# A change to a kernel

A Trainium2 kernel in raw Bass. Each change is traced through the code before it is run; then its result is given, and at the end why.

## The inputs

From the reference program:

~~~python
D_MODEL = 1024
BATCH = 1
SEQ = 256
DEPTH = 2
N_A_LAYERS = DEPTH // 2
N_B_LAYERS = DEPTH - N_A_LAYERS
N_DENSE = (DEPTH + 1) // 2
N_MOE = DEPTH // 2
D_RNN = D_MODEL
N_LRU_BLOCKS = 8
LRU_BW = D_RNN // N_LRU_BLOCKS
CONV_W = 4
LRU_C = 8.0
N_HEADS = 16
HEAD_DIM = 64
D_ATTN = N_HEADS * HEAD_DIM
Q_BLOCK = 128
D_FF = 2816
N_EXPERTS = 8
TOP_K = 2
D_EXP = 3584
EPS = 1e-6
kernel_name = "yoco_rglru_fox_moe_hybrid"
_drawn_inputs = setup_inputs
def setup_inputs(seed: int = 0) -> dict:
    key = jax.random.key(seed)
    ks = jax.random.split(key, 24)
    f32 = jnp.float32
    def nrm(k, shape, fan_in):
        return jax.random.normal(k, shape, f32) * (fan_in ** -0.5)
    x = jax.random.normal(ks[0], (BATCH, SEQ, D_MODEL), f32)
    norm_g = 1.0 + 0.02 * jax.random.normal(ks[1], (DEPTH, 2, D_MODEL), f32)
    lru_w_in = nrm(ks[2], (N_A_LAYERS, D_MODEL, 2 * D_RNN), D_MODEL)
    lru_conv_w = nrm(ks[3], (N_A_LAYERS, CONV_W, D_RNN), CONV_W)
    lru_conv_b = 0.02 * jax.random.normal(ks[4], (N_A_LAYERS, D_RNN), f32)
    lru_gate_w = nrm(ks[5], (N_A_LAYERS, 2, N_LRU_BLOCKS, LRU_BW, LRU_BW), LRU_BW)
    lru_gate_b = 0.1 * jax.random.normal(ks[6], (N_A_LAYERS, 2, D_RNN), f32)
    u = jax.random.uniform(ks[7], (N_A_LAYERS, D_RNN), f32, minval=0.9, maxval=0.999)
    s = u ** (1.0 / LRU_C)
    lru_lambda = jnp.log(s) - jnp.log1p(-s)
    lru_w_out = nrm(ks[8], (N_A_LAYERS, D_RNN, D_MODEL), D_RNN)
    kv_norm_g = 1.0 + 0.02 * jax.random.normal(ks[9], (D_MODEL,), f32)
    w_kvf = nrm(ks[10], (D_MODEL, 2 * D_ATTN + N_HEADS), D_MODEL)
    b_f = 3.0 + 0.5 * jax.random.normal(ks[11], (N_HEADS,), f32)
    fox_w_qg = nrm(ks[12], (N_B_LAYERS, D_MODEL, 2 * D_ATTN), D_MODEL)
    fox_w_o = nrm(ks[13], (N_B_LAYERS, D_ATTN, D_MODEL), D_ATTN)
    mlp_w_gu = nrm(ks[14], (N_DENSE, D_MODEL, 2 * D_FF), D_MODEL)
    mlp_w_down = nrm(ks[15], (N_DENSE, D_FF, D_MODEL), D_FF)
    moe_router = nrm(ks[16], (N_MOE, D_MODEL, N_EXPERTS), D_MODEL)
    moe_w_gu = nrm(ks[17], (N_MOE, N_EXPERTS, D_MODEL, 2 * D_EXP), D_MODEL)
    moe_w_down = nrm(ks[18], (N_MOE, N_EXPERTS, D_EXP, D_MODEL), D_EXP)
    final_norm_g = 1.0 + 0.02 * jax.random.normal(ks[19], (D_MODEL,), f32)
    return {"x": x, "norm_g": norm_g, "lru_w_in": lru_w_in, "lru_conv_w": lru_conv_w,
            "lru_conv_b": lru_conv_b, "lru_gate_w": lru_gate_w, "lru_gate_b": lru_gate_b,
            "lru_lambda": lru_lambda, "lru_w_out": lru_w_out, "kv_norm_g": kv_norm_g,
            "w_kvf": w_kvf, "b_f": b_f, "fox_w_qg": fox_w_qg, "fox_w_o": fox_w_o,
            "mlp_w_gu": mlp_w_gu, "mlp_w_down": mlp_w_down, "moe_router": moe_router,
            "moe_w_gu": moe_w_gu, "moe_w_down": moe_w_down, "final_norm_g": final_norm_g}
def setup_inputs(seed=0):
    import zlib
    import numpy as np
    out = dict(_drawn_inputs(seed))
    spreads = {}
    factors = {'kv_norm_g': 3.728, 'final_norm_g': 2.83}
    for name, (base, spread) in spreads.items():
        noise = np.random.default_rng([zlib.crc32(name.encode()), seed]).standard_normal(out[name].shape)
        drawn = base * np.exp(spread * noise) if base else spread * noise
        out[name] = __import__('jax').numpy.asarray(drawn.astype(out[name].dtype))
    for name, factor in factors.items():
        out[name] = (out[name] * factor).astype(out[name].dtype)
    return out
~~~

## The kernel

This version passes the check below. Parts that the changes do not touch are left out, as marked.

~~~python
from contextlib import ExitStack
import concourse.bass as bass
from concourse import mybir
P = 128
D = 1024
T = 256
NT = T // P
KD = D // P
NHEADS = 16
HD = D // NHEADS
D_FF = 2816
D_EXP = 3584
NE = 8
# ... lines 14 to 21 left out
HALF = D // 2
# ... lines 23 to 33 left out
CAP = 96
NG = CAP // 32
ROUNDS = 3
# ... lines 37 to 42 left out
WIDTH = 3 * (N0 + N1)
SHORT = 64
BY_COUNT = (0, 1, 4, 5, 3, 6, 7, 2)
PAD = 16
R_NORM, R_KVN, R_CB, R_CW, R_GB, R_LAM, R_END = 0, 32, 40, 48, 80, 96, 104
def yoco_kernel(nc, x_in, norm_g, lru_w_in, lru_conv_w, lru_conv_b, lru_gate_w, lru_gate_b, lru_lambda,
# ... lines 49 to 51 left out
    ALU, ACT, AX = mybir.AluOpType, mybir.ActivationFunctionType, mybir.AxisListType
    ctx = ExitStack()
    with ctx:
        def sb(name, shape, dt=f32, into=ctx):
            return into.enter_context(nc.sbuf_tensor(name, shape, dt))
        def sem(name):
            return ctx.enter_context(nc.semaphore(name))
        sb("pad_to_256_bytes", [P, 32])
        with ExitStack() as dense:
# ... lines 61 to 64 left out
            alt_parts = sb("alt_parts", [P, KD * 2 * T], f32r, dense)
        ring = sb("ring", [P, RING])
        hT = sb("hT", [P, WIDTH])
        y_sb = sb("y_sb", [P, D])
        sel_f = sb("sel_f", [P, NT, P])
        sb("pad_alt", [P, 384 - NT * P])
# ... lines 71 to 76 stand in the diff
        upto = sb("upto", [P, P])
        before = sb("before", [P, P])
        mask2 = sb("mask2", [P, 2 * P])
        iota = sb("iota", [P, P])
        rows = sb("rows", [P, P])
# ... lines 82 to 109 left out
        slot_n = sb("slot_n", [P, 1])
# ... lines 111 to 113 left out
        place = sb("place", [P, 2, 2, T])
# ... lines 115 to 134 left out
        with ExitStack() as att:
            k_T = sb("k_T", [P, KD, T], f32, att)
            q_T = sb("q_T", [P, KD, T], f32, att)
            v_sb = sb("v_sb", [P, NT, D], f32, att)
# ... lines 139 to 143 left out
        with ExitStack() as side:
# ... lines 145 to 149 left out
        with ExitStack() as ffn:
            hid_hi = sb("hid_hi", [P, 2, 512], f32r, ffn)
            hid_lo = sb("hid_lo", [P, 2, 512], f32r, ffn)
            silu = sb("silu", [P, WIDE], f32, ffn)
            hid = sb("hid", [P, WIDE], f32, ffn)
        with ExitStack() as moe:
            silu_e = sb("silu_e", [P, WIDTH], f32, moe)
# ... lines 157 to 169 stand in the diff
            sb("to_w_T", [P, WIDTH + NT * CAP - NT * D], f32, entry)
            sel = sb("sel", [P, NT + 1, CAP], f32, entry)
        with ExitStack() as last:
            y_hi = sb("y_hi", [P, D], f32r, last)
            y_lo = sb("y_lo", [P, D], f32r, last)
            sb("hid_e_and_sel_n", [P, 2 * WIDTH - 2 * D + NT * CAP], f32, last)
# ... lines 176 to 180 left out
        tok_ps = banks2[3][:, 0:NG * T]
# ... lines 182 to 186 left out
        bank = [banks2[i // 2][:, (i % 2) * 512:(i % 2 + 1) * 512] for i in range(8)]
        raw_full = [sem(f"raw_full{i}") for i in range(RAW)]
        hi_done, lo_done, unit_used = sem("hi_done"), sem("lo_done"), sem("unit_used")
        x0_loaded, x1_loaded, rows_loaded, bf_loaded, gatew_loaded = (sem(n) for n in ("x0_loaded", "x1_loaded", "rows_loaded", "bf_loaded", "gatew_loaded"))
        first_hi, first_lo, rstd0_ready, msq0_ready = sem("first_hi"), sem("first_lo"), sem("rstd0_ready"), sem("msq0_ready")
        smallw_loaded, gfin_loaded, stored = (sem(n) for n in ("smallw_loaded", "gfin_loaded", "stored"))
        blank, consts = sem("blank"), sem("consts")
        rows_T, cols_ready = sem("rows_T"), sem("cols_ready")
        small_hi, small_lo = sem("small_hi"), sem("small_lo")
        lam_abs, lam_exp = sem("lam_abs"), sem("lam_exp")
        sq_act, rstd_ready, xs_ready = (sem(n) for n in ("sq_act", "rstd_ready", "xs_ready"))
        ms_ready, rms_ready, xs_act_ready, w_part, d_part, hT_done = (sem(n) for n in ("ms_ready", "rms_ready", "xs_act_ready", "w_part", "d_part", "hT_done"))
        norm_T, act_hi_done, act_lo_done = sem("norm_T"), sem("act_hi_done"), sem("act_lo_done")
        link_v = sem("link_v")
        tap_ready, xc_ready, gates_done, half_ready = (sem(n) for n in ("tap_ready", "xc_ready", "gates_done", "half_ready"))
        sig_done, loga_ready, decay_done, bx_done, sqrt_done, gelu_done = (sem(n) for n in ("sig_done", "loga_ready", "decay_done", "bx_done", "sqrt_done", "gelu_done"))
        yl_ready, alt_hi_done, alt_lo_done, x_added = (sem(n) for n in ("yl_ready", "alt_hi_done", "alt_lo_done", "x_added"))
        silu_done, h_done, hid_hi_done, hid_lo_done = (sem(n) for n in ("silu_done", "h_done", "hid_hi_done", "hid_lo_done"))
        gate_copied, gate_added, up_half, up_copied, up_added, low_copied = (sem(n) for n in ("gate_copied", "gate_added", "up_half", "up_copied", "up_added", "low_copied"))
        f_done, f_abs, f_exp, c_blank, c_ready, c_hi_done, c_lo_done, c_sel_ready = (sem(n) for n in ("f_done", "f_abs", "f_exp", "c_blank", "c_ready", "c_hi_done", "c_lo_done", "c_sel_ready"))
        k_ready, v_ready, q_ready, tg_ready = (sem(n) for n in ("k_ready", "v_ready", "q_ready", "tg_ready"))
        s_done, s_ready, p_exp, p_norm, pt_done, pt_ready, pv_done, o_ready, g_done = (sem(n) for n in ("s_done", "s_ready", "p_exp", "p_norm", "pt_done", "pt_ready", "pv_done", "o_ready", "g_done"))
        logits_done, o_part, v1_ready, e_ready, mask_ready, rank_done, njobs_ready = (sem(n) for n in ("logits_done", "o_part", "v1_ready", "e_ready", "mask_ready", "rank_done", "njobs_ready"))
        src_ready, ranks_read, counts_read = sem("src_ready"), sem("ranks_read"), sem("counts_read")
# ... lines 211 to 217 stand in the diff
        down_0_full = [sem(f"down_0_full{i}") for i in range(2)]
        part_done = sem("part_done")
        x_final, out_ready, y_half, sq4_act, sq4_dve, ms4_ready = (sem(n) for n in ("x_final", "out_ready", "y_half", "sq4_act", "sq4_dve", "ms4_ready"))
        def cols256(w, c):
            return w.rearrange("(k p) n -> p k n", p=P)[:, :, bass.ds(c * 256, 256)]
        def square(w, col_half, k_half):
            return w.rearrange("(k p) n -> p k n", p=P)[:, 4 * k_half:4 * k_half + 4, HALF * col_half:HALF * col_half + HALF]
# ... lines 225 to 255 left out
        def down_fill(j, u, last=False):
# ... lines 257 to 263 left out
        def _(sp):
# ... lines 265 to 303 left out
            def step(j, e, e_next):
                for k in range(KD):
                    sp.wait_ge(unit_used, used_in(j, k - 7))
                    gate(j + 1, e_next, k)
                of_ring = 6 if isinstance(j, int) and j == 0 else 7
                for u in range(of_ring):
                    sp.wait_ge(unit_used, used_in(j, u + 2))
                    down(j, e, u)
                for k in range(KD):
                    sp.wait_ge(unit_used, used_in(j, 9 + min(k, of_ring - 1)))
                    up(j + 1, e_next, k)
            def keep_half(rr):
                into = (down_0[:], xs[:].rearrange("p t d -> p (t d)"))[rr]
                sp.dma_start(into, e_dn[0][:, 6, 2 * D * rr:2 * D * rr + 2 * D]).then_inc(down_0_full[rr], 16)
# ... lines 318 to 361 left out
        def _(pool):
# ... lines 363 to 382 left out
            g.iota(slot_n[:], [[1, 1]], base=0, channel_multiplier=1,
                   allow_small_or_imprecise_dtypes=True).then_inc(slots_ready, 1)
            for t, ready in enumerate((rstd0_ready, rstd_ready)):
                pool.wait_ge(sq_act, t + 1)
                g.tensor_scalar(msq[:, 0, t:t + 1], ss[:, 0, t:t + 1], 1.0 / D, EPS, ALU.mult, ALU.add).then_inc(msq0_ready, 1)
# ... lines 388 to 390 left out
            pool.dma_start(wf_raw[:], w_kvf.rearrange("(k p) n -> p k n", p=P)[:, :, 2 * D:]).then_inc(smallw_loaded, 16)
# ... lines 392 to 437 left out
        def _(act):
            a = nc.scalar
            def split_hi(u, n=0):
# ... lines 441 to 443 left out
                a.activation(split_of(u)[0][:, :], raw[:, u % RAW, :], ACT.Copy).then_inc(hi_done, 1)
            def squares(t):
                a.activation(xs[:, t, :], x[:, t, :], ACT.Square, accum_out=ss[:, 0, t:t + 1]).then_inc(sq_act, 1)
            def norm_hi(gain, hi):
                for c in range(KD):
                    if c % 2 == 0:
                        act.wait_ge(norm_T, c // 2 + 1)
                    a.activation(hi[:, c, :], bank[c // 2][:, (c % 2) * T:(c % 2 + 1) * T], ACT.Copy,
                                 scale=cols[:, gain + c:gain + c + 1]).then_inc(act_hi_done, 1)
            def block_hi(n, t, gain, hi):
                for c in range(KD):
# ... lines 455 to 457 left out
                    a.activation(hi[:, c, t * P:(t + 1) * P], bank[4 + c // 2][:, lo:lo + P], ACT.Copy,
                                 scale=cols[:, gain + c:gain + c + 1]).then_inc(act_hi_done, 1)
# ... lines 460 to 474 left out
            a.activation(by_chunk_half(w_hi[:, 0, :], 0), by_chunk_half(raw[:, 0, :], 0), ACT.Copy).then_inc(first_hi, 1)
            act.wait_ge(cols_ready, 1)
            norm_hi(R_NORM, act_hi)
            a.activation(by_chunk_half(w_hi[:, 0, :], 1), by_chunk_half(raw[:, 0, :], 1), ACT.Copy).then_inc(hi_done, 1)
            split_hi(1)
            act.wait_ge(lam_abs, 1)
            a.activation(lam_s[:, 1, :], lam_s[:, 0, :], ACT.Exp, scale=-1.0).then_inc(lam_exp, 1)
# ... lines 482 to 488 left out
            def gate_tanhs(j):
                act.wait_ge(half_ready, 1)
                for c in (2 * j, 2 * j + 1):
# ... lines 492 to 494 left out
                    a.activation(th[:, c, :], bank[c % 4][:, 0:T], ACT.Tanh, scale=0.5, bias=half_gb[:, c:c + 1]).then_inc(sig_done, 1)
                    a.activation(i_sb[:, j % 2, c % 2, :], bank[c % 4][:, T:2 * T], ACT.Tanh, scale=0.5,
                                 bias=half_gb[:, KD + c:KD + c + 1]).then_inc(sig_done, 1)
            def decays(h):
                part = slice(4 * h, 4 * h + 4)
                act.wait_ge(loga_ready, h + 1)
                a.activation(decay[:, part, :], th[:, part, :], ACT.Exp, scale=-2.0).then_inc(decay_done, 1)
                act.wait_ge(decay_done, 2 * h + 1)
                a.activation(th[:, part, :], th[:, part, :], ACT.Tanh).then_inc(decay_done, 1)
            def half_sqrt(h):
                part = slice(4 * h, 4 * h + 4)
                act.wait_ge(decay_done, 2 * h + 2)
                a.activation(th[:, part, :], th[:, part, :], ACT.Sqrt, scale=0.25).then_inc(sqrt_done, 1)
# ... lines 508 to 511 left out
            def gated_hi(c):
                act.wait_ge(yl_ready, c + 1)
                a.activation(alt_hi[:, 2 * c:2 * c + 2, :], gelu[:, 2 * c:2 * c + 2, :], ACT.Copy).then_inc(alt_hi_done, 1)
# ... lines 515 to 544 left out
            a.activation(wf_hi[:], wf_raw[:], ACT.Copy).then_inc(small_hi, 1)
# ... lines 546 to 553 left out
            def gate_copy(u_gate, n):
                act.wait_ge(unit_used, units(u_gate, n) + 1)
                a.activation(gate_sum, gate_parts[:, :, 1, :], ACT.Copy).then_inc(gate_copied, 1)
# ... lines 557 to 560 left out
            def ff_hid(u_up, n, p, m):
                for f in range(2):
# ... lines 563 to 566 left out
                    a.activation(up_sum[:, f, :], up_parts[:, f, 1, :], ACT.Copy).then_inc(up_copied, 1)
                    act.wait_ge(h_done, 2 * p + f)
                    a.activation(hid_hi[:, m % 2, f * T:(f + 1) * T], hid[:, f * T:(f + 1) * T], ACT.Copy).then_inc(hid_hi_done, 1)
# ... lines 570 to 573 left out
            a.activation(hid_hi[:, 0, :].rearrange("p (k n) -> p k n", k=2), first_hid_T, ACT.Copy).then_inc(hid_hi_done, 1)
# ... lines 575 to 599 left out
            for k in range(1, 13):
                if k == 2:
                    act.wait_ge(act_lo_done, 5 * KD)
                    for c in range(KD):
                        a.activation(act_hi[:, c, :], bank[4 + c // 2][:, (c % 2) * T:(c % 2 + 1) * T], ACT.Copy,
                                     scale=cols[:, R_NORM + 2 * KD + c:R_NORM + 2 * KD + c + 1]).then_inc(act_hi_done, 1)
                if k == 12:
                    exps(0)
                if k == 5:
                    act.wait_ge(f_abs, 1)
                    a.activation(f_s[:, 2, :], f_s[:, 1, :], ACT.Exp, scale=-1.0).then_inc(f_exp, 1)
                if k == 9:
                    act.wait_ge(c_ready, 1)
                    act.wait_ge(c_blank, 1)
                    for row in (0, 64):
                        a.activation(c_neg[row:row + NHEADS, :], f_s[:, 0, :], ACT.Copy, scale=-1.0).then_inc(c_hi_done, 1)
                if k in (2, 4):
                    half = (k - 2) // 2
                    act.wait_ge(unit_used, U_V + k)
                    for t in range(NT):
                        a.activation(v_sb[:, t, HALF * half:HALF * half + HALF], bank[2 * half + t][:], ACT.Copy).then_inc(v_ready, 1)
                if 5 <= k <= 8:
                    act.wait_ge(unit_used, U_V + k)
                    a.activation(k_T[:, 2 * (k - 5):2 * (k - 5) + 2, :], unit_parts[(k - 5) % 2][:, :, 1, :],
                                 ACT.Copy).then_inc(low_copied, 1)
                if 9 <= k <= 11:
                    act.wait_ge(unit_used, U_V + k)
                    a.activation(q_T[:, 2 * (k - 9):2 * (k - 9) + 2, :], unit_parts[(k - 9) % 2][:, :, 1, :],
                                 ACT.Copy, scale=HD ** -0.5).then_inc(low_copied, 1)
                if k == 12:
                    act.wait_ge(unit_used, U_V + k)
                    a.activation(q_T[:, 6:8, :], bank[7][:].rearrange("p (c n) -> p c n", c=2), ACT.Copy, scale=HD ** -0.5).then_inc(q_ready, 1)
                if k < 12:
                    split_hi(U_V + k + LEAD)
            def probs_T(i):
# ... lines 635 to 637 left out
                a.activation(prob_T[:], banks2[1][:].rearrange("p (e n) -> p e n", e=2)[:, :, 0:3 * P], ACT.Copy).then_inc(pt_ready, 1)
            def out_gate(i):
# ... lines 640 to 643 left out
                a.activation(tg[:, i, :], bank[6 + i % 2][:, 0:T], ACT.Tanh, scale=0.5).then_inc(tg_ready, 1)
            def heads_hi(i):
                act.wait_ge(o_ready, i + 1)
                a.activation(alt_hi[:, i, :], q_T[:, i, :], ACT.Copy, scale=0.5).then_inc(alt_hi_done, 1)
# ... lines 648 to 663 left out
            def copy_xT(t, half):
                act.wait_ge(xT_done, 2 * t + half + 1)
                a.activation(x_T[:, 4 * half:4 * half + 4, t * P:(t + 1) * P], bank[6 + t][:].rearrange("p (c n) -> p c n", c=4),
                             ACT.Copy).then_inc(xT_copied, 1)
            def source(t):
                act.wait_ge(rstd3_ready, t + 1)
                a.activation(x_rs[:, t, :], x[:, t, :], ACT.Copy, scale=rstd3[:, t:t + 1]).then_inc(src_ready, 1)
# ... lines 671 to 676 left out
            for c in (0, 1, 4, 5):
                act.wait_ge(gathered, c // 2 + 1)
                a.activation(tokT[:, :, c, :], bank[4 + c // 2][:, (c % 2) * CAP:(c % 2 + 1) * CAP].rearrange("p (g m) -> p g m", g=NG), ACT.Copy,
                             scale=cols[:, R_NORM + 3 * KD + c:R_NORM + 3 * KD + c + 1]).then_inc(tok_act, 1)
            def expert_silu(j, short=False):
                act.wait_ge(part_done, 4 * j + 1)
                a.activation(silu_e[:, AB0:AB1], ab0_ps, ACT.Silu).then_inc(e_silu, 1)
                if short:
# ... lines 685 to 687 left out
                a.activation(silu_e[:, AB1:C0].rearrange("p (b n) -> p b n", b=2), ab1_ps, ACT.Silu).then_inc(e_silu, 2 if short else 1)
                if not short:
                    act.wait_ge(unit_used, gate_used(j))
                    a.activation(silu_e[:, C0:WIDTH], c_ps, ACT.Silu).then_inc(e_silu, 1)
            def copy_y(j, short=False):
                act.wait_ge(unit_used, used_in(j, 15))
                for half in range(2):
                    last = a.activation(y_sb[0:64, HALF * half:HALF * half + HALF], y_ab_ps[64 * half:64 * half + 64, :], ACT.Copy)
# ... lines 696 to 701 stand in the diff
                act.wait_ge(v1_ready, 1)
                for t in range(NT):
                    a.activation(route[:, 5, t, :], route[:, 0, t, :], ACT.Exp, bias=rcol[:, 0, t:t + 1]).then_inc(e_ready, 1)
            exponentials()
            a.activation(scrap[:], ident[:, 0:1], ACT.Silu)
            expert_silu(0)
            act.wait_ge(njobs_ready, 1)
# ... lines 709 to 727 stand in the diff
            for n, (t, half) in enumerate(((0, 0), (1, 0), (0, 1))):
                w = slice(HALF * half, HALF * half + HALF)
                act.wait_ge(x_final, n + 1)
                a.activation(xs[:, t, w], x[:, t, w], ACT.Square, scale=1.0 / 32, accum_out=ms4[:, half, t:t + 1]).then_inc(sq4_act, 1)
        @block.vector
        def _(dve):
# ... lines 734 to 739 left out
            def split_lo(u, n=0):
                dve.wait_ge(hi_done, units(u, n) + 1)
                v.tensor_tensor(split_of(u)[1][:, :], raw[:, u % RAW, :], split_of(u)[0][:, :].bitcast(f32),
                                ALU.subtract).then_inc(lo_done, 1)
            def norm_lo(before, gain, hi, lo, first_bank=0, chunks=range(KD)):
                for c in chunks:
                    if c % 2 == 0:
                        dve.wait_ge(act_hi_done, before + c + 2)
                    v.scalar_tensor_tensor(out=lo[:, c, :], in0=bank[first_bank + c // 2][:, (c % 2) * T:(c % 2 + 1) * T],
                                           scalar=cols[:, gain + c:gain + c + 1], in1=hi[:, c, :].bitcast(f32),
                                           op0=ALU.mult, op1=ALU.subtract).then_inc(act_lo_done, 1)
            def block_lo(n, t, gain, hi, lo, chunks=range(KD)):
                for c in chunks:
# ... lines 753 to 755 left out
                    v.scalar_tensor_tensor(out=lo[:, c, t * P:(t + 1) * P], in0=bank[4 + c // 2][:, at:at + P],
                                           scalar=cols[:, gain + c:gain + c + 1], in1=hi[:, c, t * P:(t + 1) * P].bitcast(f32),
                                           op0=ALU.mult, op1=ALU.subtract).then_inc(act_lo_done, 1)
# ... lines 759 to 776 left out
            def block1_scale(n):
                dve.wait_ge(rms_ready, 2 * n)
                v.tensor_scalar(xs[:, 1, 0:HALF], x[:, 1, 0:HALF], rstd[:, n, 1:2], None, ALU.mult).then_inc(xs_ready, 1)
# ... lines 780 to 809 left out
            v.tensor_tensor(*first_unit(0), ALU.subtract).then_inc(first_lo, 1)
            norm_lo(0, R_NORM, act_hi, act_lo)
            dve.wait_ge(hi_done, 1)
            v.tensor_tensor(*first_unit(1), ALU.subtract).then_inc(lo_done, 1)
# ... lines 814 to 819 left out
            def gated_lo(c):
                part = slice(2 * c, 2 * c + 2)
                dve.wait_ge(alt_hi_done, c + 1)
                v.tensor_tensor(alt_lo[:, part, :], gelu[:, part, :], alt_hi[:, part, :].bitcast(f32), ALU.subtract).then_inc(alt_lo_done, 1)
# ... lines 824 to 913 left out
            def ff_hid(p, m):
                for f in range(2):
# ... lines 916 to 924 left out
                    v.tensor_tensor(hid_lo[:, m % 2, part], hid[:, part], hid_hi[:, m % 2, part].bitcast(f32),
                                    ALU.subtract).then_inc(hid_lo_done, 1)
# ... lines 927 to 932 left out
            v.tensor_tensor(hid_lo[:, 0, :].rearrange("p (k n) -> p k n", k=2), first_hid_T,
                            hid_hi[:, 0, :].bitcast(f32).rearrange("p (k n) -> p k n", k=2), ALU.subtract).then_inc(hid_lo_done, 1)
# ... lines 935 to 951 left out
            v.tensor_tensor(wf_lo[:], wf_raw[:], wf_hi[:].bitcast(f32), ALU.subtract).then_inc(small_lo, 1)
# ... lines 953 to 987 left out
            for k in range(1, 12):
# ... lines 989 to 1013 left out
                if k == 10:
                    dve.wait_ge(c_hi_done, 2)
                    for row in (32, 96):
                        v.scalar_tensor_tensor(out=c_neg[row:row + NHEADS, :], in0=f_s[:, 0, :], scalar=-1.0,
                                               in1=c_neg[0:NHEADS, :].bitcast(f32), op0=ALU.mult, op1=ALU.subtract).then_inc(c_lo_done, 1)
# ... lines 1019 to 1047 left out
            def heads_lo(i):
                dve.wait_ge(alt_hi_done, 4 + i + 1)
                v.scalar_tensor_tensor(out=alt_lo[:, i, :], in0=q_T[:, i, :], scalar=0.5, in1=alt_hi[:, i, :].bitcast(f32),
                                       op0=ALU.mult, op1=ALU.subtract).then_inc(alt_lo_done, 1)
# ... lines 1052 to 1085 left out
            def first_expert(t):
                dve.wait_ge(rank_done, t + 1)
                link(v.tensor_tensor(slot0[:, t:t + 1], route[:, OFF, t, 0:1], rank_ps[t][:, 0:1], ALU.add))
                v.tensor_scalar(sel[:, 2 * t, :], iota[:, 0:CAP], slot0[:, t:t + 1], None, ALU.is_equal).then_inc(sel_built, 1)
# ... lines 1090 to 1171 left out
            def expert_products(j, short=False):
# ... lines 1173 to 1175 left out
                for part, (at, n, ps) in enumerate(((AB0, N0, bank[0:2]), (AB1, N1, bank[2:4]), (C0, N0, bank[4:5]), (C1, N1, bank[5:6]))):
                    if short and part >= 2:
                        continue
                    if part == (1 if short else 2):
# ... lines 1180 to 1185 left out
                    if part != 2:
                        last.then_inc(e_h, 2 if short and part else 1)
            def expert_transposes(j, short=False):
                dve.wait_ge(e_h, 3 * j + 3)
                n = C0 if short else WIDTH
                v.transpose(hT[:, 0:n], hid_e[:, 0:n]).then_inc(e_hT, 1)
            def copy_y(j):
                dve.wait_ge(y_free_a, j + 1)
                for half in range(2):
# ... lines 1195 to 1201 stand in the diff
            def transpose_tokens(j, half):
                if half == 0:
                    dve.wait_ge(tok_gathered, j)
                else:
                    dve.wait_ge(unit_used, used_in(j - 1, 0))
                of_chunks = lambda tile: tile.rearrange("p (g c) -> p g c", g=NG)[:, :, 4 * 32 * half:4 * 32 * half + 4 * 32]
                v.transpose(of_chunks(tokT[:].rearrange("p g k m -> p (g k m)")), of_chunks(tok_ps)).then_inc(tok_dve, 1)
            def job_selection(j, rows_of):
                v.tensor_scalar(row_n[:], rows_of, -float(CAP), None, ALU.add).then_inc(sel_n_built, 1)
                dve.wait_ge(sel_n_built, 3 * j - 2)
                for t in range(NT):
                    last = v.tensor_scalar(sel_n[:, t, :], iota[:, 0:CAP], row_n[:, 0, t:t + 1], None, ALU.is_equal)
                last.then_inc(sel_n_built, 1)
                dve.wait_ge(sel_n_built, 3 * j - 1)
                for t in range(NT):
                    last = v.scalar_tensor_tensor(out=sel_n[:, t, :], in0=iota[:, 0:CAP], scalar=row_n[:, 1, t:t + 1], in1=sel_n[:, t, :],
                                                  op0=ALU.is_equal, op1=ALU.add)
                last.then_inc(sel_n_built, 1)
            def place_by_column():
                expert_gates()
                of_rows = lambda n: gain_bc[:, n * HALF:n * HALF + HALF].rearrange("p (c t m) -> p c t m", c=2, t=NT)
                for n, of_token in enumerate((row_f[:, 0, :, :], gate_t[:])):
                    for c in range(2):
                        for t in range(NT):
                            last = v.tensor_scalar(of_rows(n)[:, c, t, :], ident[:], of_token[:, c, t:t + 1], None, ALU.mult)
                last.then_inc(diag_built, 1)
            def copy_places():
# ... lines 1229 to 1242 stand in the diff
                expert_products(j, short)
                if ahead:
                    transpose_tokens(j + 1, 1)
                expert_transposes(j, short)
                if ahead >= 2:
                    job_selection(j + 2, row_n[:])
                if ahead == 3:
                    copy_places()
                    dve.wait_ge(place_ready, 1)
                    dve.wait_ge(slots_ready, 1)
                if ahead:
                    weights_by_slot(j)
            def last_selection():
                for t in range(NT):
                    for at in (0, SHORT):
                        last = v.tensor_scalar(sel_f[:, t, at:at + SHORT], iota[:, 0:SHORT], slot_l[:, t:t + 1], None, ALU.is_equal)
                last.then_inc(sell_built, 1)
            def expert_gates():
# ... lines 1261 to 1263 left out
                link(v.tensor_reduce(rcol[:, 3, :], both(GATE), AX.X, ALU.add))
# ... lines 1265 to 1273 left out
                link(v.tensor_reduce(gate_l[:], both(GATE), AX.X, ALU.add))
                link(v.tensor_tensor(gate_l[:], gate_l[:], rcol[:, 1, :], ALU.mult))
            v.tensor_copy(route[:, EQ, 1, :], rank_ps[1]).then_inc(ranks_read, 1)
            for c in (2, 3, 6, 7):
                dve.wait_ge(gathered, c // 2 + 1)
                v.tensor_scalar(tokT[:, :, c, :], bank[4 + c // 2][:, (c % 2) * CAP:(c % 2 + 1) * CAP].rearrange("p (g m) -> p g m", g=NG), cols[:, R_NORM + 3 * KD + c:R_NORM + 3 * KD + c + 1],
# ... lines 1280 to 1286 left out
            dve.wait_ge(rows_ready, 1)
            job_selection(1, row_f[:, 0, :, :])
            place_by_column()
            expert_hid(0, ahead=3)
            dve.wait_ge(njobs_ready, 1)
            middle = dve.value_load(rounds[0:1, 0:1], min_val=1, max_val=NE * (ROUNDS - 1) + 1)
# ... lines 1293 to 1299 stand in the diff
                add_y(i + 2)
                expert_hid(i + 3)
# ... lines 1302 to 1308 stand in the diff
            expert_hid(middle + 5, ahead=1)
            copy_y(middle + 5)
            add_y(middle + 5)
            expert_hid(middle + 6, short=True, ahead=0)
            dve.wait_ge(sell_T, 1)
            v.tensor_copy(sel_T[:], bank[4][:, 0:T]).then_inc(selT_ready, 1)
            dve.wait_ge(y_added, 2 * (middle + 6))
            def last_y_lo(half):
                w = slice(HALF * half, HALF * half + HALF)
                dve.wait_ge(yhi_done, half + 1)
                v.tensor_tensor(y_lo[:, w], y_half_ps[half], y_hi[:, w].bitcast(f32), ALU.subtract).then_inc(ylo_done, 1)
            def add_last(t, half):
                w = slice(HALF * half, HALF * half + HALF)
# ... lines 1322 to 1344 left out
        def _(pe):
            t_ = nc.tensor
# ... lines 1347 to 1431 left out
            t_.transpose(bank[7][:, 0:R_END], rows[0:R_END, :], ident[0:R_END, 0:R_END]).then_inc(rows_T, 1)
# ... lines 1433 to 1632 left out
            def rank_of_block0():
                transpose_half(1, 0)
                pe.wait_ge(mask_ready, 1)
                t_.matmul(bank[0][:, 0:NE], before[:], m0, start=True, stop=True).then_inc(rank_done, 1)
# ... lines 1637 to 1663 left out
            t_.matmul(bank[2][:, 0:NE], before[:], m1, start=False, stop=True).then_inc(rank_done, 1)
            t_.matmul(bank[3][:, 0:NE], ones[:, 0:P], m0, start=True, stop=False)
            t_.matmul(bank[3][:, 0:NE], ones[:, 0:P], m1, start=False, stop=True).then_inc(total_done, 1)
# ... lines 1667 to 1672 left out
            def wide_unit(fill, k, short=False, before=None):
# ... lines 1674 to 1677 left out
                for part in range(2 if short else 3):
# ... lines 1679 to 1686 left out
                    elif k == KD - 1:
                        last.then_inc(part_done, 2 if short else 1)
# ... lines 1689 to 1733 left out
            def gather_tokens(j, short=False):
                pe.wait_ge(sel_n_built, 3 * j)
                pe.wait_ge(xsg_ready, NT)
                for g in range(SHORT // 32 if short else NG):
                    for t in range(NT):
                        for q in range(4):
                            last = t_.matmul(tok_ps[32 * q:32 * q + 32, T * g:T * g + T], sel_n[:, t, 32 * g:32 * g + 32],
                                             xs_g[:, t, T * q:T * q + T], start=t == 0, stop=t == NT - 1)
                last.then_inc(tok_gathered, 1)
# ... lines 1743 to 1757 stand in the diff
                    if first and k == 5:
                        spread_places()
                    wide_unit(gate_fill(j + 1, k), k, next_short, (lambda part: pe.wait_ge(e_h, 3 * j + part + 1)) if k == 0 else None)
                if first:
                    pe.wait_ge(place_ready, 1)
                pe.wait_ge(e_hT, j + 1)
# ... lines 1764 to 1778 stand in the diff
            def last_job(j):
                pe.wait_ge(y_added, 2 * j)
                pe.wait_ge(e_hT, j + 1)
                for u in range(6):
                    if u == 2:
                        pe.wait_ge(e_h, 3 * j + 3)
                        pe.wait_ge(sell_built, 1)
                        for t in range(NT):
                            last = t_.transpose(bank[4][:, t * P:(t + 1) * P], sel_f[:, t, :], ident[:])
# ... lines 1788 to 1797 left out
            for k in range(KD):
                pe.wait_ge((tok_act, tok_dve)[k // 2 % 2], 2 * (k // 4) + k % 2 + 1)
                wide_unit(gate_fill(0, k), k, False, first_waits if k == 0 else None)
            for k in range(KD):
                if k == 4:
                    gather_tokens(1, True)
# ... lines 1804 to 1817 stand in the diff
                pe.wait_ge(yhi_done, half + 1)
                pe.wait_ge(selT_ready, 1)
                for t in range(NT):
                    t_.matmul(bank[2 * t + half], sel_T[:, t * P:(t + 1) * P], y_hi[:, w], start=True, stop=False)
                pe.wait_ge(ylo_done, half + 1)
                for t in range(NT):
                    t_.matmul(bank[2 * t + half], sel_T[:, t * P:(t + 1) * P], y_lo[:, w], start=False, stop=True).then_inc(scattered, 1)
# ... lines 1825 to 1827 left out
def kernel(**inputs):
# ... lines 1829 to 1837 left out
    out = nc.dram_tensor("out_0", (1, T, D), mybir.dt.float32, kind="ExternalOutput").ap()
# ... lines 1839 to 1841 left out
~~~

## The check

Each version is built for the chip and then run in the instruction-level simulator with its race detector on. The run must end, and the outputs must be finite and agree with the reference within bounds. A version can fail by a data race, a semaphore race, a deadlock, NaN or inf, wrong values, a read of memory that it has not written, or a refusal by the build. The simulator fills memory that was never written with NaN and refuses most reads of bytes that still belong to an earlier tile.

## Change 1, to the kernel above

~~~diff
--- before.py
+++ after.py
@@ -71,6 +71,8 @@
         act_hi, act_lo, alt_hi, alt_lo = (tile[:].rearrange("p (k h n) -> p k h n", k=KD, h=2)[:, :, h, :]
                                           for tile in (act_parts, alt_parts) for h in range(2))
         x = sb("x", [P, NT, D])
+        with ExitStack() as placed:
+            y_parts = sb("y_parts", [P, 2, D], f32r, placed)
         xs = sb("xs", [P, NT, D])
         ident = sb("ident", [P, P])
         ones = sb("ones", [P, T])
@@ -157,13 +159,17 @@
             hid_e = sb("hid_e", [P, WIDTH], f32, moe)
             sel_n = sb("sel_n", [P, NT, CAP], f32, moe)
             w_T = sb("w_T", [P, 2, T], f32, moe)
-            sb("pad_w_T", [P, NG * T - NT * CAP - 2 * T], f32, moe)
+            slot_gate = sb("slot_gate", [P, 1], f32, moe)
+            sb("pad_w_T", [P, NG * T - NT * CAP - 2 * T - 8], f32, moe)
             down_0 = sb("down_0", [P, 2 * D], f32, moe)
             gain_bc = sb("gain_bc", [P, D], f32, moe)
             xs_g = sb("xs_g", [P, NT, D], f32, moe)
             yc_part = sb("yc_part", [P, 512], f32, moe)
             sb("pad_yc", [P, 64], f32, moe)
             tokT = sb("tokT", [P, NG, KD, 32], f32, moe)
+        with ExitStack() as picked:
+            sb("to_gain", [P, 2 * WIDTH + NG * T + 2 * D], f32, picked)
+            slot_of = sb("slot_of", [P, T], f32r, picked)
         with ExitStack() as entry:
             sb("router_and_heads", [P, WIDTH], f32, entry)
             x_rs = sb("x_rs", [P, NT, D], f32, entry)
@@ -211,7 +217,7 @@
         sq3_dve, rstd3_ready, xT_done, xT_copied, total_done, ranks_copied, pool_link = (sem(n) for n in ("sq3_dve", "rstd3_ready", "xT_done", "xT_copied", "total_done", "ranks_copied", "pool_link"))
         sel_built, sel_blank, gathered, tok_act, tok_dve = (sem(n) for n in ("sel_built", "sel_blank", "gathered", "tok_act", "tok_dve"))
         gmoe_loaded, xsg_ready, rows_ready = (sem(n) for n in ("gmoe_loaded", "xsg_ready", "rows_ready"))
-        tok_gathered, sel_n_built, y_free_a, y_free_d, y_placed, y_added, w_built, slots_ready, diag_built, place_done, place_ready = (sem(n) for n in ("tok_gathered", "sel_n_built", "y_free_a", "y_free_d", "y_placed", "y_added", "w_built", "slots_ready", "diag_built", "place_done", "place_ready"))
+        tok_gathered, sel_n_built, y_free_a, y_free_d, y_placed, y_added, w_built, y_part_hi, y_part_lo, slots_ready, diag_built, place_done, place_ready = (sem(n) for n in ("tok_gathered", "sel_n_built", "y_free_a", "y_free_d", "y_placed", "y_added", "w_built", "y_part_hi", "y_part_lo", "slots_ready", "diag_built", "place_done", "place_ready"))
         sell_built, sell_T, selT_ready, yhi_done, ylo_done, scattered = (sem(n) for n in ("sell_built", "sell_T", "selT_ready", "yhi_done", "ylo_done", "scattered"))
         e_silu, e_h, e_hT = (sem(n) for n in ("e_silu", "e_h", "e_hT"))
         slot_full = [sem(f"slot_full{i}") for i in range(KD)]
@@ -696,6 +702,12 @@
                 if not short:
                     last = a.activation(yc_part[0:64, :], y_c_ps[64:128, :], ACT.Copy)
                 last.then_inc(y_free_a, 1)
+            def y_high(j, sums, short=False):
+                act.wait_ge(y_free_a, j + 1)
+                act.wait_ge(y_free_d, sums)
+                act.wait_ge(w_built, 3 * j + 3)
+                n = SHORT if short else CAP
+                a.activation(y_parts[0:n, 0, :], y_sb[0:n, :], ACT.Copy, scale=slot_gate[0:n, 0:1]).then_inc(y_part_hi, 1)
             def step(j, next_short=False):
                 expert_silu(j + 1, next_short)
             def exponentials():
@@ -709,19 +721,26 @@
             middle = act.value_load(rounds[0:1, 0:1], min_val=1, max_val=NE * (ROUNDS - 1) + 1)
             step(0, next_short=True)
             copy_y(0)
+            y_high(0, 1)
             step(1)
             copy_y(1, short=True)
+            y_high(1, 1, True)
             with act.Fori(0, middle) as i:
                 step(i + 2)
                 copy_y(i + 2)
+                y_high(i + 2, i + 2)
             step(middle + 2, next_short=True)
             copy_y(middle + 2)
+            y_high(middle + 2, middle + 2)
             step(middle + 3)
             copy_y(middle + 3, short=True)
+            y_high(middle + 3, middle + 2, True)
             step(middle + 4)
             copy_y(middle + 4)
+            y_high(middle + 4, middle + 3)
             step(middle + 5, next_short=True)
             copy_y(middle + 5)
+            y_high(middle + 5, middle + 4)
             for half in range(2):
                 act.wait_ge(y_half, 3 + half)
                 a.activation(y_hi[:, HALF * half:HALF * half + HALF], y_half_ps[half], ACT.Copy).then_inc(yhi_done, 1)
@@ -1195,7 +1214,13 @@
                     of = slice(32 * half, 32 * half + 32)
                     last = v.tensor_tensor(y_sb[64:CAP, HALF * half:HALF * half + HALF], y_c_ps[of, :], yc_part[of, :], ALU.add)
                 last.then_inc(y_free_d, 1)
-            def add_y(j):
+            def y_low(j, short=False):
+                dve.wait_ge(y_part_hi, j + 1)
+                n = SHORT if short else CAP
+                v.scalar_tensor_tensor(out=y_parts[0:n, 1, :], in0=y_sb[0:n, :], scalar=slot_gate[0:n, 0:1], in1=y_parts[0:n, 0, :].bitcast(f32),
+                                       op0=ALU.mult, op1=ALU.subtract).then_inc(y_part_lo, 1)
+            def add_y(j, short=False):
+                y_low(j, short)
                 for t in range(NT):
                     dve.wait_ge(y_placed, 2 * j + t + 1)
                     v.tensor_tensor(x[:, t, :], banks2[3][:], x[:, t, :], ALU.add).then_inc(y_added, 1)
@@ -1229,14 +1254,18 @@
                 dve.wait_ge(place_done, 1)
                 v.tensor_copy(place[:].rearrange("p n c m -> p (n c m)"), banks2[3][:]).then_inc(place_ready, 1)
             def weights_by_slot(j):
-                dve.wait_ge(w_built, 2 * j)
+                dve.wait_ge(w_built, 3 * j)
                 for c in range(2):
                     last = v.scalar_tensor_tensor(out=w_T[0:CAP, c, :], in0=place[0:CAP, 0, c, :], scalar=slot_n[0:CAP, 0:1], in1=place[0:CAP, 1, c, :],
                                                   op0=ALU.is_equal, op1=ALU.mult)
                 last.then_inc(w_built, 1)
-                dve.wait_ge(w_built, 2 * j + 1)
-                v.tensor_scalar(slot_n[:], slot_n[:], float(CAP), None, ALU.add)
-                v.tensor_tensor(w_T[0:CAP, 0, :], w_T[0:CAP, 0, :], w_T[0:CAP, 1, :], ALU.add).then_inc(w_built, 1)
+                dve.wait_ge(w_built, 3 * j + 1)
+                v.tensor_scalar(slot_of[0:CAP, :], place[0:CAP, 0, 0, :], slot_n[0:CAP, 0:1], None, ALU.is_equal)
+                v.tensor_reduce(slot_gate[0:CAP, :], w_T[0:CAP, :, :].rearrange("p c m -> p (c m)"), AX.X, ALU.add).then_inc(w_built, 1)
+                dve.wait_ge(w_built, 3 * j + 2)
+                v.scalar_tensor_tensor(out=slot_of[0:CAP, :], in0=place[0:CAP, 0, 1, :], scalar=slot_n[0:CAP, 0:1], in1=slot_of[0:CAP, :].bitcast(f32),
+                                       op0=ALU.is_equal, op1=ALU.add)
+                v.tensor_scalar(slot_n[:], slot_n[:], float(CAP), None, ALU.add).then_inc(w_built, 1)
             def expert_hid(j, short=False, ahead=2):
                 if ahead:
                     transpose_tokens(j + 1, 0)
@@ -1293,7 +1322,7 @@
             copy_y(0)
             add_y(0)
             expert_hid(1, short=True)
-            add_y(1)
+            add_y(1, True)
             expert_hid(2)
             with dve.Fori(0, middle) as i:
                 copy_y(i + 2)
@@ -1302,7 +1331,7 @@
             copy_y(middle + 2)
             add_y(middle + 2)
             expert_hid(middle + 3, short=True)
-            add_y(middle + 3)
+            add_y(middle + 3, True)
             expert_hid(middle + 4)
             copy_y(middle + 4)
             add_y(middle + 4)
@@ -1743,15 +1772,16 @@
             def place_y(j, t, short=False):
                 n = SHORT if short else CAP
                 for half in range(2):
-                    last = t_.matmul(bank[6 + half], w_T[0:n, 0, t * P:(t + 1) * P], y_sb[0:n, HALF * half:HALF * half + HALF],
-                                     start=True, stop=True)
+                    for part in range(2):
+                        last = t_.matmul(bank[6 + half], slot_of[0:n, t * P:(t + 1) * P], y_parts[0:n, part, HALF * half:HALF * half + HALF],
+                                         start=part == 0, stop=part == 1)
                 last.then_inc(y_placed, 1)
             def spread_places():
                 pe.wait_ge(diag_built, 1)
                 for n in range(2):
                     last = t_.matmul(bank[6 + n], ones[:, 0:P], gain_bc[:, n * HALF:n * HALF + HALF], start=True, stop=True)
                 last.then_inc(place_done, 1)
-            def step(j, sums, short=False, next_short=False, more=True, short_ahead=False, first=False):
+            def step(j, short=False, next_short=False, more=True, short_ahead=False, first=False):
                 for k in range(KD):
                     if k % 4 == 0:
                         pe.wait_ge(tok_dve, 4 + 2 * j + 1 + k // 4)
@@ -1764,15 +1794,14 @@
                 for u in range(7):
                     down(None if first and u == 6 else down_fill(j, u), u, short)
                 for k in range(KD):
-                    if k == 1:
-                        pe.wait_ge(y_free_a, j + 1)
-                        pe.wait_ge(y_free_d, sums)
-                        pe.wait_ge(w_built, 2 * j + 2)
+                    if k == 2:
+                        pe.wait_ge(w_built, 3 * j + 3)
+                        pe.wait_ge(y_part_lo, j + 1)
                         place_y(j, 0, short)
-                    if k == 3:
+                    if k == 4:
                         pe.wait_ge(y_added, 2 * j + 1)
                         place_y(j, 1, short)
-                    if more and k == 5:
+                    if more and k == 6:
                         pe.wait_ge(y_added, 2 * j + 2)
                         gather_tokens(j + 2, short_ahead)
                     wide_unit(up_fill(j + 1, k), k, next_short, (lambda part: pe.wait_ge(e_silu, 3 * j + 3 + part + 1)) if k == 0 else None)
@@ -1804,14 +1833,14 @@
                 wide_unit(up_fill(0, k), k, False, (lambda part: pe.wait_ge(e_silu, part + 1)) if k == 0 else None)
             pe.wait_ge(njobs_ready, 1)
             middle = pe.value_load(rounds[0:1, 0:1], min_val=1, max_val=NE * (ROUNDS - 1) + 1)
-            step(0, 1, next_short=True, first=True)
-            step(1, 1, short=True)
+            step(0, next_short=True, first=True)
+            step(1, short=True)
             with pe.Fori(0, middle) as i:
-                step(i + 2, i + 2)
-            step(middle + 2, middle + 2, next_short=True)
-            step(middle + 3, middle + 2, short=True)
-            step(middle + 4, middle + 3, short_ahead=True)
-            step(middle + 5, middle + 4, next_short=True, more=False)
+                step(i + 2)
+            step(middle + 2, next_short=True)
+            step(middle + 3, short=True)
+            step(middle + 4, short_ahead=True)
+            step(middle + 5, next_short=True, more=False)
             last_job(middle + 6)
             for half in range(2):
                 w = slice(HALF * half, HALF * half + HALF)
~~~

### Trace

**Step 1. The hunks in order.**
- `y_parts` [P,2,D] f32r is allocated in a stack that closes before `xs`, so it lies on `xs`.
- `slot_gate` [P,1] goes after `w_T`, and the pad shrinks by 8 floats. `slot_of` [P,T] f32r goes after a `to_gain` pad.
- Two semaphores are new: `y_part_hi` and `y_part_lo`.
- ScalarE gains `y_high`, called after each `copy_y`.
- VectorE gains `y_low` at the head of `add_y`, and `add_y(1)` and `add_y(middle + 3)` pass short.
- `weights_by_slot` now makes three `w_built` increments per job and writes `slot_of` and `slot_gate`.
- `place_y` does two f32r matmuls per half into banks 6 and 7.
- The TensorE `step` loses `sums`, drops the `y_free_a`/`y_free_d` waits, and moves its work from k = 1, 3, 5 to k = 2, 4, 6.

**Step 2. Where do the overlays land?** `to_gain` is `2 * WIDTH + NG * T + 2 * D`. In the `moe` stack, `gain_bc` follows two WIDTH tiles, then `sel_n` 192, `w_T` 512, `slot_gate`, a pad of 768-192-512-8 = 56, then `down_0` 2D. If the one-float tile takes 8 floats (32 bytes), the group is still 768 and nothing behind it moves. Were it to take one float, `gain_bc` would start 7 floats earlier and `slot_of` (256 floats) would still lie wholly inside its 1024. `y_parts` has exactly the bytes of `xs`. The `entry` tile `sel` is 288 floats from the start of `w_T`, short of `slot_gate` at 512. No pad goes negative.

**Step 3. Is `xs` free when `y_high(0)` writes it?** `keep_half(1)` loads half of `e_dn[0]` unit 6 into `xs`, and job 0 reads it at `down(None if first and u == 6 ...)`. `copy_y(0)` waits `unit_used` at `used_in(0, 15)` before it reads job 0's finished sums, so the unit 6 matmuls have ended. `y_high(0)` follows on the same queue and waits `y_free_a` 1. Only job 0 has `first`. The final `Square` into `xs` waits `x_final`, which comes after the last job, and `last_job` waits `y_added` 2j. Those sums required the final `place_y`, so no matmul still reads `y_parts`.

**Step 4. Is `gain_bc` free when `slot_of` is written?** It holds the diagonals that `spread_places` reads. `expert_hid(0, ahead=3)` runs `copy_places`, which waits `place_done`, before `weights_by_slot(0)`. That closes the early side. On the late side, a load of the final gain (`gfin_loaded`) is named, but its destination and wait stand in omitted lines. The printed lines show no later write of `gain_bc`, so this stays a residual doubt.

**Step 5. `w_built` by hand.** Job 0 waits 0; the products give 1. It waits 1; `slot_of` first half, then the reduce gives 2. It waits 2; `slot_of` second half, then the `slot_n` step gives 3. Job 1 starts at 3, and job j ends at 3j+3, which is what ScalarE and TensorE wait for.

Does the second half read a finished `slot_of`? The first-half op carries no increment, but the reduce behind it does, and the wait is on the reduce. The Trainium skill calls VectorE a strict FIFO, and says a semaphore or one intervening op removes the stale same-engine read; both are present here. The `slot_n` step writes the scalar that the op before it reads. This is write after read; the skill's per-op drain keeps the next op from starting until the pipe empties. The increment 3j+3 likewise stands behind the `slot_of` write on that queue.

**Step 6. Are the numbers the same?** The old form was the sum over tokens of (place = slot) × gate × y. The new `slot_gate` is the row sum of `w_T` over both choices and all 256 tokens. A slot holds one token, so that is its gate. `slot_of` is the 0/1 match, exact in f32r. Hi is the rounded gate·y; lo is gate·y minus hi. The two matmuls add with `start=part == 0, stop=part == 1`. Empty slots give zero gate and a zero row. Short jobs use rows 0:64 in `y_high`, `y_low` and `place_y` alike, so stale rows 64:96 are not read.

**Step 7. Operands.** The `Copy` with a `[n,1]` scale has the form of `norm_hi`. `y_low` reads SBUF tensors starting at partition 0 throughout, so the different-quadrant hang does not arise. The reduce writes f32. Both matmul operands are f32r, each written under an f32r name; N is 512 in one bank, and K is 96 or 64 from partition 0. The skill gives no rule against that.

**Step 8. Do the removed waits leave banks 6 and 7 or `y_sb` open?** TensorE now waits `y_part_lo` j+1. `y_low(j)` waits `y_part_hi` j+1, and `y_high(j)` waits `y_free_a` j+1 and `y_free_d` at the old `sums`. Counts of `y_free_d`: job 0 gives 1; job 1 none; job i+2 gives i+2; middle+2 gives middle+2; middle+3 none; middle+4 gives middle+3; middle+5 gives middle+4. The `y_high` arguments match one by one. The chain carries both old waits.

**Step 9. Reuse in the next trip.** `copy_y(j+1)` on ScalarE overwrites `y_sb` after `used_in(j+1, 15)`. TensorE reaches that only after waiting `y_part_lo` j+1, so `y_low(j)` has read. The same wait comes after both `place_y(j, t)`, so `y_high(j+1)` may write `y_parts`. VectorE rewrites `slot_of` and `slot_gate` in `weights_by_slot(j+1)`, behind `add_y(j)`, whose waits are `y_part_hi` j+1 and `y_placed` 2j+2; both foreign readers have finished. This holds for j = 0, a loop trip, and middle+4 to middle+5.

**Step 10. Can the engines lock?** Job 0: ScalarE runs `expert_silu(1)`, `copy_y(0)`, `y_high(0)`. VectorE runs `expert_hid(0)`, `copy_y(0)`, `y_low(0)`, then waits for placement. TensorE passes k = 0 on the silu of job 1, already issued before `y_high(0)`, and reaches k = 2. `place_y(0, 1)` at k = 4 needs `y_added` 1, and the gather at k = 6 needs 2; `add_y(0)` gives both. Short job 1: `y_high` needs `w_built` 6 from `expert_hid(1)`, which precedes `add_y(1, True)`. No cycle appears. In the last step, middle+5, `more=False` skips the gather.

**Step 11. Does the later gather harm `tokT`?** `transpose_tokens(j, 0)` takes `tok_gathered` as leave to overwrite chunks 0 to 3. At k = 6 the up units 0 to 5 stand before the gather, more than before. Half 1 keeps its own `unit_used` wait. The order only tightens.

**Step 12. Weighing.** No printed line yields a fault. The riskiest access is `slot_of` on `gain_bc`; its early side is closed by `dve.wait_ge(place_done, 1)`, while a possible reload of that tile is not shown. Next is `y_parts` on `xs`, closed by the `used_in(j, 15)` wait in `copy_y`. The forecast is that the version passes.

Verdict before the run: it passes the check (chance of passing: 71 in 100).

### Result

The version failed with a data race.

~~~text
RaceCondition: Single-core race (core 0)
WRITE(slot_n) without proper synchronization with prior op READ(slot_n) which is DVE instruction #566, but this WRITE is only synchronized with DVE instructions through #565.
Prior Instruction I-4657 : DVE TensorScalarPtr wait:S[w_built]>=2 out=[dt.float32r@slot_of_set:[[256, 96], [1, 256]]] in=[dt.float32@place_set+256:[[1024, 96], [1, 256]], dt.float32@slot_n_set:[[1, 96], [1, 1]], dt.float32@slot_of_set:[[256, 96], [1, 256]]] op0=AluOpType.is_equal reverse0=False op1=AluOpType.add reverse1=False apply_transpose=False is_tensor_scalar_addr=False is_scalar_tensor_tensor=True is_tensor_tensor_scan=False negate_second_output=False 
Current Instruction I-4658 : DVE TensorScalarPtr out=[dt.float32@slot_n_set:[[1, 128], [1, 1]]] in=[dt.float32@slot_n_set:[[1, 128], [1, 1]], 96] op0=AluOpType.add reverse0=False op1=AluOpType.bypass reverse1=False apply_transpose=False is_tensor_scalar_addr=False is_scalar_tensor_tensor=False is_tensor_tensor_scan=False negate_second_output=False  update:S[w_built]++1
~~~

## Trying a fix

In `weights_by_slot(0)`, VectorE #566, the `scalar_tensor_tensor` into `slot_of`, reads `slot_n[0:CAP, 0:1]`. The next instruction adds 96 to all 128 rows of `slot_n`. The #566 line waits for `w_built` 2: the products gave 1 and the reduce gave 2, so the wait reaches only #565, the reduce. #566 carries no increment and the write no wait. Step 5 let queue order and the drain stand for completion. The change set this off by placing a new reader of `slot_n` directly before its update; formerly the `2 * j + 1` wait covered every reader. One repair is an increment on #566 and a wait before the update. Keeping that on `w_built` makes four increments per job, so every printed wait moves from 3j to 4j, inside the loops too. No other printed place shows the slip.

~~~diff
--- before.py
+++ after.py
@@ -706,5 +706,5 @@
                 act.wait_ge(y_free_a, j + 1)
                 act.wait_ge(y_free_d, sums)
-                act.wait_ge(w_built, 3 * j + 3)
+                act.wait_ge(w_built, 4 * j + 4)
                 n = SHORT if short else CAP
                 a.activation(y_parts[0:n, 0, :], y_sb[0:n, :], ACT.Copy, scale=slot_gate[0:n, 0:1]).then_inc(y_part_hi, 1)
@@ -1255,15 +1255,16 @@
                 v.tensor_copy(place[:].rearrange("p n c m -> p (n c m)"), banks2[3][:]).then_inc(place_ready, 1)
             def weights_by_slot(j):
-                dve.wait_ge(w_built, 3 * j)
+                dve.wait_ge(w_built, 4 * j)
                 for c in range(2):
                     last = v.scalar_tensor_tensor(out=w_T[0:CAP, c, :], in0=place[0:CAP, 0, c, :], scalar=slot_n[0:CAP, 0:1], in1=place[0:CAP, 1, c, :],
                                                   op0=ALU.is_equal, op1=ALU.mult)
                 last.then_inc(w_built, 1)
-                dve.wait_ge(w_built, 3 * j + 1)
+                dve.wait_ge(w_built, 4 * j + 1)
                 v.tensor_scalar(slot_of[0:CAP, :], place[0:CAP, 0, 0, :], slot_n[0:CAP, 0:1], None, ALU.is_equal)
                 v.tensor_reduce(slot_gate[0:CAP, :], w_T[0:CAP, :, :].rearrange("p c m -> p (c m)"), AX.X, ALU.add).then_inc(w_built, 1)
-                dve.wait_ge(w_built, 3 * j + 2)
+                dve.wait_ge(w_built, 4 * j + 2)
                 v.scalar_tensor_tensor(out=slot_of[0:CAP, :], in0=place[0:CAP, 0, 1, :], scalar=slot_n[0:CAP, 0:1], in1=slot_of[0:CAP, :].bitcast(f32),
-                                       op0=ALU.is_equal, op1=ALU.add)
+                                       op0=ALU.is_equal, op1=ALU.add).then_inc(w_built, 1)
+                dve.wait_ge(w_built, 4 * j + 3)
                 v.tensor_scalar(slot_n[:], slot_n[:], float(CAP), None, ALU.add).then_inc(w_built, 1)
             def expert_hid(j, short=False, ahead=2):
@@ -1796,5 +1797,5 @@
                 for k in range(KD):
                     if k == 2:
-                        pe.wait_ge(w_built, 3 * j + 3)
+                        pe.wait_ge(w_built, 4 * j + 4)
                         pe.wait_ge(y_part_lo, j + 1)
                         place_y(j, 0, short)
~~~

The wait for 4j+3 counts the increment of the last reader, so the update of `slot_n` is ordered behind it. Job j starts at 4j and ends at 4j+4, which ScalarE and TensorE await; the new wait depends only on earlier VectorE work, so it adds no cycle. A miscounted wait in a left-out line would be the new risk. A later fault may still be hidden, chiefly a load of the final gain over `slot_of` on `gain_bc`. Chance of passing: 80 in 100.

The patched version passed the check.

The pass confirms that the counted wait orders the `slot_n` update and that the overlays on `gain_bc` and `xs` hold in this check; the patched version was not run on a chip. The patch cures the fault and keeps the whole change. Its `4 * j + 4` waits on ScalarE and TensorE also cover the `slot_n` update, which neither reads, as before; `4 * j + 3` already counts the last `slot_of` write. An increment on #566 is one repair; an increment on a later VectorE compute instruction that stands before the update, with a wait for it, would order the pair as well.

## Why change 1 failed

The deciding rule comes from the message: queue order alone does not order a VectorE write after an earlier VectorE read of the same bytes. The checker credits a wait that covers the reader's own increment or that of a later VectorE compute instruction, directly or through another engine's waits, or an explicit drain between the two. Before the change, the `slot_n` step followed `dve.wait_ge(w_built, 2 * j + 1)`, met by the last instruction that read `slot_n`.

Neither version was run on a chip, so whether the pair does harm there is unclear.

The trace in hindsight. Step 5 reached the exact pair and closed it wrongly: "This is write after read; the skill's per-op drain keeps the next op from starting until the pipe empties." The VectorE page that it leans on calls the DRAIN a start-to-start gap and not a data-visibility fence, and says that a next op that is not held starts earlier. By that page's model this write is not held: every SBUF operand of the pair starts in partition quadrant 0. The drain therefore could not serve as the ordering.

The count in step 5, which gives 1, 2, 3 for job 0, holds for the version traced. Its remark that increment 3j+3 stands behind the `slot_of` write also holds: a wait that counts the increment of a later VectorE compute instruction covers that write. Step 12's "No printed line yields a fault" was false, since both instructions of the reported pair are printed. Step 12 then ranked the `gain_bc` overlay as the riskiest access, and the patched version passed with that overlay unchanged.

To carry over. When a VectorE instruction that reads a tile is inserted ahead of a VectorE write to the same bytes, check that the write comes after an explicit drain, or after a wait that covers an increment of the new reader or of a later VectorE compute instruction, directly or through another engine's waits. Neither queue order nor VectorE's per-op drain satisfies this checker for such a pair.
